# A change to a kernel

A Trainium2 kernel in raw Bass. Each change is traced through the code before it is run; then its result is given, and at the end why.

## The inputs

From the reference program:

~~~python
D_MODEL = 1024
BATCH = 1
SEQ = 128
DEPTH = 2
DEC_BATCH = 1
DEC_SEQ = 512
PAST_LEN = 128
GRID_W = 64
EPS = 1e-6
GLA_HEADS = 4
GLA_DK = 64
GLA_DV = 128
GLA_LOWRANK = 16
GLA_TAU = 16.0
GLA_CHUNK = 64
GLA_QK = GLA_HEADS * GLA_DK
GLA_V = GLA_HEADS * GLA_DV
POOL_GROUPS = 4
POOL_GROUP_DIM = 128
POOL_WINDOWS = (2, 4, 8, 16)
POOL_DIM = POOL_GROUPS * POOL_GROUP_DIM
IN0_DIM = 2 * GLA_QK + 2 * GLA_V + 2 * GLA_LOWRANK + POOL_DIM
MIX0_DIM = GLA_V + POOL_DIM
ATT_HEADS = 16
ATT_KV_HEADS = 4
ATT_HD = 64
ATT_WINDOW = 128
ATT_BLOCK = 128
ROPE_THETA = 10000.0
IN1_DIM = (ATT_HEADS + 2 * ATT_KV_HEADS) * ATT_HD
PEER_HEADS = 8
PEER_NKEYS = 128
PEER_N = PEER_NKEYS * PEER_NKEYS
PEER_QDIM = 256
PEER_HALF = PEER_QDIM // 2
PEER_TOPK = 16
PEER_TOK_BLOCK = 128
kernel_name = 'hybrid_flow_ctx_prefix_step'
~~~

The reference program's inputs, by name, type and shape:

~~~text
x_prompt: float32 [1, 128, 1024]
x_sample: float32 [1, 512, 1024]
state_l0_gla: float32 [1, 2, 4, 64, 128]
cache_l1_k: float32 [1, 128, 4, 64]
cache_l1_v: float32 [1, 128, 4, 64]
c: float32 [1, 1024]
c_ctx: float32 [1024]
l0_w_mod: float32 [1024, 6144]
l0_b_mod: float32 [6144]
l0_norm1: float32 [1024]
l0_w_in: float32 [1024, 2080]
l0_w_alpha_f: float32 [16, 256]
l0_b_alpha_f: float32 [256]
l0_w_alpha_b: float32 [16, 256]
l0_b_alpha_b: float32 [256]
l0_gla_norm: float32 [128]
l0_pool_w: float32 [4, 128, 128]
l0_pool_scale: float32 [512]
l0_w_out: float32 [1024, 1024]
l0_norm2: float32 [1024]
l0_peer_wq: float32 [1024, 2048]
l0_peer_keys: float32 [8, 2, 128, 128]
l0_peer_u: float32 [16384, 1024]
l0_peer_v: float32 [16384, 1024]
l1_w_mod: float32 [1024, 6144]
l1_b_mod: float32 [6144]
l1_norm1: float32 [1024]
l1_w_in: float32 [1024, 1536]
l1_q_norm: float32 [64]
l1_k_norm: float32 [64]
l1_sink: float32 [16]
l1_w_out: float32 [1024, 1024]
l1_norm2: float32 [1024]
l1_peer_wq: float32 [1024, 2048]
l1_peer_keys: float32 [8, 2, 128, 128]
l1_peer_u: float32 [16384, 1024]
l1_peer_v: float32 [16384, 1024]
~~~

## The kernel

This version passes the check below. Parts that the changes do not touch are left out, as marked.

~~~python
from contextlib import ExitStack
import numpy as np
import concourse.bass as bass
from concourse import mybir
F32 = mybir.dt.float32
I32 = mybir.dt.int32
U32 = mybir.dt.uint32
U8 = mybir.dt.uint8
ALU = mybir.AluOpType
ACT = mybir.ActivationFunctionType
AX = mybir.AxisListType
P = 128
D = 1024
DK = D // P
PROMPT_TILES = 1
LATENT_TILES = 4
TILES = PROMPT_TILES + LATENT_TILES
TOK = TILES * P
EPS = 1e-6
# ... lines 20 to 27 left out
QH, KVH, HD = 16, 4, 64
IN1 = (QH + 2 * KVH) * HD
GRID_W = 64
PH, NKEYS, TOPK = 8, 128, 16
SLOTS = PH * TOPK
RING = 8
MODW = 6 * D
# ... lines 35 to 62 left out
    for v, (first, last) in enumerate(((1, 1), (1, 0), (0, 0), (0, 1))):
# ... lines 64 to 73 left out
        src = np.arange(P)[:, None]
# ... lines 75 to 77 left out
def rope_constants():
    half = HD // 2
# ... lines 80 to 86 left out
    shape = (LATENT_TILES, P, HD)
# ... lines 88 to 99 left out
        self.bg, self.fill = None, None
# ... lines 101 to 124 left out
        for sem in self.cleared:
            nc.release_semaphore(sem)
        self.cleared = list(clear)
class Stage:
    def __init__(self, core, tag, units=0, rate=None):
        self.core, self.tag, self.stack, self.sems = core, tag, ExitStack(), []
        self.units = units
        self.rate, self.on_pe, self.lead = rate if rate else (0.0, None, 0)
    def __enter__(self):
        self.stack.__enter__()
        self.base = self.core.fill.goal if self.core.fill else 0
        if self.rate:
            self.core.fill.on_pe = self.on_pe
            self.core.fill.align(self.base + self.lead)
            self.base = self.core.fill.goal
        return self
    def __exit__(self, kind, *e):
        if kind is None and self.sems:
            if self.core.fill:
                self.core.fill.align(self.base + int(self.units * self.rate))
            self.core.meet(self.sems)
        return self.stack.__exit__(kind, *e)
    def tick(self, name, eng, unit):
        if self.core.fill and self.rate:
            self.core.fill.upto(name, eng, self.base + int(unit * self.rate))
    def sb(self, name, shape, dt=F32):
        return self.stack.enter_context(self.core.nc.sbuf_tensor(f"{self.tag}_{name}", shape, dt))
    def ps(self, name, shape):
        return self.stack.enter_context(self.core.nc.psum_tensor(f"{self.tag}_{name}", shape, F32))
    def sem(self, name):
        self.sems.append(self.core.nc.alloc_semaphore(f"{self.tag}_{name}"))
        return self.sems[-1]
class Order:
    def __init__(self, eng, sem):
        self.eng, self.sem, self.n = eng, sem, 0
    def __call__(self, ins):
        ins.then_inc(self.sem, 1)
        self.n += 1
        self.eng.wait_ge(self.sem, self.n)
def broadcast_row(row):
    return row.partition_broadcast(P)
def cond_of(tiles):
    return 0 if tiles[0] < PROMPT_TILES else 1
def modulation_stage(core, layer, tag, silu, chunks, w_slots=2, rate=None, tokens_too=False):
    nc, a, env = core.nc, core.a, core.env
    CH = 512
    with Stage(core, tag, chunks, rate) as s:
        w = s.sb("w", [P, w_slots, DK, CH])
        cond = s.sb("cond", [P, DK, 2])
        gate = s.sb("gate", [P, DK, 2])
# ... lines 175 to 180 left out
        w_in = [s.sem(f"w_in{i}") for i in range(w_slots)]
        stored = s.sem("stored")
        exp_done, dve_order, silu_done = s.sem("exp_done"), s.sem("dve_order"), s.sem("silu_done")
# ... lines 184 to 262 left out
        mm = nc.tensor.matmul(out[lo:lo + 32, :], silu[:, k, :], w[:, k, :], start=(k < 4), stop=(k >= 4))
    return mm
def norm_stage(core, tag, tiles, layer, norm, which, hT, rate=None):
    nc, a, env = core.nc, core.a, core.env
    x, h, ident = env["x"], env["h"], env["ident"]
    conds = sorted({cond_of([t]) for t in tiles})
    row_of = [conds.index(cond_of([t])) for t in tiles]
    NT = len(tiles)
    base = layer * MODW + which * 3 * D
    with Stage(core, tag, NT, rate) as s:
        gain = s.sb("gain", [P, D])
        ma = s.sb("scale", [P, len(conds), D])
        mb = s.sb("shift", [P, len(conds), D])
        ss = s.sb("ss", [P, NT])
        ps = s.ps("ps", [P, 2, D])
        mod_in, sq_done, mean_done, sqrt_done = s.sem("mod_in"), s.sem("sq_done"), s.sem("mean_done"), s.sem("sqrt_done")
        dve_order, act_order, h_done, tr_done, hT_done = (s.sem("dve_order"), s.sem("act_order"), s.sem("h_done"),
                                                          s.sem("tr_done"), s.sem("hT_done"))
        block = core.block
        @block.sync
        def _(sp):
            sp.dma_start(gain[:], broadcast_row(norm)).then_inc(mod_in, 16)
            if tag == "p0_pnorm":
                env["early"].wait_rows(sp, 1, 2)
            for i, c in enumerate(conds):
                sp.dma_start(ma[:, i, :], broadcast_row(env["mods"][c, base + D:base + 2 * D])).then_inc(mod_in, 16)
                sp.dma_start(mb[:, i, :], broadcast_row(env["mods"][c, base:base + D])).then_inc(mod_in, 16)
        @block.scalar
        def _(act):
# ... lines 292 to 296 left out
            sq.then_inc(sq_done, 1)
            act.wait_ge(mean_done, 1)
            nc.scalar.activation(ss[:], ss[:], ACT.Sqrt).then_inc(sqrt_done, 1)
            for i in range(NT):
                act.wait_ge(tr_done, i + 1)
                nc.scalar.activation(hT[:, :, i * P:(i + 1) * P],
                                     ps[:, i % 2, :].rearrange("p (k n) -> p k n", k=DK), ACT.Copy).then_inc(hT_done, 1)
                s.tick("scalar", act, i + 1)
        @block.vector
        def _(dve):
            order = Order(dve, dve_order)
            dve.wait_ge(mod_in, 16 + 32 * len(conds))
            for i in range(len(conds)):
                order(nc.vector.scalar_tensor_tensor(ma[:, i, :], ma[:, i, :], 1.0, gain[:], ALU.add, ALU.mult))
            dve.wait_ge(sq_done, 1)
            nc.vector.tensor_scalar(ss[:], ss[:], 1.0 / D, EPS, ALU.mult, ALU.add).then_inc(mean_done, 1)
            dve.wait_ge(sqrt_done, 1)
            order(nc.vector.reciprocal(ss[:], ss[:]))
            for i, t in enumerate(tiles):
                order(nc.vector.scalar_tensor_tensor(h[:, t, :], x[:, t, :], ss[:, i:i + 1], ma[:, row_of[i], :], ALU.mult, ALU.mult))
                nc.vector.tensor_tensor(h[:, t, :], h[:, t, :], mb[:, row_of[i], :], ALU.add).then_inc(h_done, 1)
                s.tick("vector", dve, i + 1)
        @block.tensor
        def _(pe):
            for i, t in enumerate(tiles):
                pe.wait_ge(h_done, i + 1)
                if i >= 2:
                    pe.wait_ge(hT_done, i - 1)
                for k in range(DK):
                    mm = nc.tensor.transpose(ps[:, i % 2, k * P:(k + 1) * P], h[:, t, k * P:(k + 1) * P], ident[:])
                mm.then_inc(tr_done, 1)
                s.tick("tensor", pe, i + 1)
def projection_stage(core, tag, NT, hT, w_dram, n_out, chunk, out, rate=None):
    nc = core.nc
    n_chunks = n_out // chunk
    rows = out if isinstance(out, list) else [out[:, t, :] for t in range(NT)]
    with Stage(core, tag, n_chunks * NT, rate) as s:
        w = s.sb("w", [P, 2, DK, chunk])
        ps = s.ps("ps", [P, 4, 512])
        w_in = [s.sem(f"w_in{i}") for i in range(2)]
# ... lines 337 to 339 left out
        def _(sp):
            for n in range(n_chunks):
                if n >= 2:
                    sp.wait_ge(mm_done, (n - 1) * NT)
                sp.dma_start(w[:, n % 2].rearrange("p k n -> p (k n)"), w_dram[n]).then_inc(w_in[n % 2], 16)
        @block.tensor
        def _(pe):
            for n in range(n_chunks):
                pe.wait_ge(w_in[n % 2], n // 2 * 16 + 16)
# ... lines 349 to 356 left out
                    s.tick("tensor", pe, i + 1)
        @block.scalar
        def _(act):
            for n in range(n_chunks):
                for t in range(NT):
                    i = n * NT + t
                    act.wait_ge(mm_done, i + 1)
                    nc.scalar.activation(rows[t][:, n * chunk:(n + 1) * chunk], ps[:, i % 4, 0:chunk],
                                         ACT.Copy).then_inc(out_done, 1)
                    s.tick("scalar", act, i + 1)
        @block.vector
        def _(dve):
            for i in range(n_chunks * NT):
# ... lines 370 to 449 stand in the diff
    prompt = cond_of(tiles) == 0
    with Stage(core, tag, NT, rate) as s:
        wz = s.sb("wz", [2 * LOWRANK + 1, 2 * QK])
        zT = s.sb("zT", [2 * LOWRANK + 1, P])
        sixteenth = s.sb("sixteenth", [P, 1])
        u = s.sb("u", [P, 2 * QK])
        kx = s.sb("kx", [P, 2, QK])
        ku = s.sb("ku", [P, 2, QK])
        eb = s.sb("eb", [P, NT, 4])
        cs = s.sb("cs", [P, NT, 4, DV])
        pl, pk, pb, pc, pz = (s.ps(n, [P, 512]) for n in ("pl", "pk", "pb", "pc", "pz"))
        wz_clear, wz_in, st_in, st_out = s.sem("wz_clear"), s.sem("wz_in"), s.sem("st_in"), s.sem("st_out")
# ... lines 462 to 464 left out
        act_order, dve_order = s.sem("act_order"), s.sem("dve_order")
# ... lines 466 to 485 left out
        def _(pe):
            pe.wait_ge(wz_in, 80)
            def decays(t):
                if t:
                    pe.wait_ge(zt_done, t)
                nc.tensor.transpose(pz[0:2 * LOWRANK, 0:P], pr[:, t, Z0:Z0 + 2 * LOWRANK], env["ident"][:]).then_inc(zt_tr, 1)
# ... lines 492 to 526 left out
        def _(act):
            order = Order(act, act_order)
            act.wait_ge(wz_clear, 3)
            def decays(t):
# ... lines 531 to 533 left out
                nc.scalar.activation(zT[0:2 * LOWRANK, :], pz[0:2 * LOWRANK, 0:P], ACT.Copy).then_inc(zt_done, 1)
# ... lines 535 to 584 left out
def gla_stage(core, tag, tiles, which, pr, la, st, mix, rate=None):
    nc, a, env = core.nc, core.a, core.env
    latent = cond_of(tiles) == 1
    HALVES = 2
# ... lines 589 to 593 left out
    with Stage(core, tag, 2 * SUBS, rate) as s:
# ... lines 595 to 604 left out
        ss = s.sb("ss", [P, HEADS0])
        r_of = [qe[:].rearrange("p d l n -> p (d l n)")[:, i * VW:(i + 1) * VW] for i in range(len(which))]
        pd = s.ps("pd", [P, SL * P])
        pt = pd[:, 0:2 * P].rearrange("p (j n) -> p j n", j=2)
        pscore = s.ps("pscore", [P, 2, 512])
        pscore = pscore[:].rearrange("p hh (j n) -> p hh j n", n=P)
        po = s.ps("po", [P, 2, 512])
        po_heads = po[:].rearrange("p b (hf v) -> p hf b v", v=DV)[:, 0:2]
        const_in, gn_in, tr_done, qkT_done, d_mm, e_done, qe_done, ke_done = (
            s.sem(n) for n in ("const_in", "gn_in", "tr_done", "qkT_done", "d_mm", "e_done", "qe_done", "ke_done"))
        score_mm, score_used, o_mm, sq_done, mean_done, sqrt_done, r_exp, r_done, mix_done = (
            s.sem(n) for n in ("score_mm", "score_used", "o_mm", "sq_done", "mean_done", "sqrt_done", "r_exp", "r_done", "mix_done"))
        dve_order = s.sem("dve_order")
        block = core.block
        def place(n):
            i, half = divmod(n, HALVES)
# ... lines 621 to 627 left out
        def _(pe):
            def turn(n):
                t, half = place(n)
                if n:
                    pe.wait_ge(e_done, 2 * n)
                for j in range(2):
                    mm = nc.tensor.transpose(pt[:, j, :], pr[:, t, (2 * j + half) * P:(2 * j + half + 1) * P], env["ident"][:])
                mm.then_inc(tr_done, 1)
            def decays(u):
                n, d = divmod(u, 2)
                t, half = place(n)
# ... lines 639 to 645 left out
            def scores(u, b):
                n, d = divmod(u, 2)
                t, half = place(n)
# ... lines 649 to 675 left out
            def values(n):
                t, half = place(n)
# ... lines 678 to 707 left out
        def _(act):
            def turn(n):
                t, half = place(n)
                act.wait_ge(tr_done, n + 1)
                if n >= 2:
                    act.wait_ge(ke_done, 4 * (n - 1))
                    act.wait_ge(score_mm, 4 * (n - 1))
                nc.scalar.activation(qkT[:, half, :], pt[:, 0, :], ACT.Copy, scale=2 * DKH ** -0.5)
                nc.scalar.activation(qkT[:, 2 + half, :], pt[:, 1, :], ACT.Copy).then_inc(qkT_done, 1)
# ... lines 717 to 823 left out
def pool_stage(core, tag, tiles, which, pr, mix, rate=None):
    nc, a = core.nc, core.a
    NT = len(tiles)
# ... lines 827 to 833 left out
        py = s.ps("py", [P, 2, VW])
# ... lines 835 to 880 left out
def qk_stage(core, tag, tiles, which, pr, qT, kT, vc, rate=None):
    nc, a, env = core.nc, core.a, core.env
    NT = len(which)
# ... lines 884 to 886 left out
    QKH = QH + KVH
    W = QKH * HD
    STEPS = 8
    with Stage(core, tag, STEPS * NT, rate) as s:
        gain = s.sb("gain", [P, 2, HD])
        rope = s.sb("rope", [P, 2, LATENT_TILES, HD])
        kc = s.sb("kc", [P, KVH, HD])
        turn = s.sb("turn", [P, 2, 2, NT, HD])
        sq = s.sb("sq", [P, NT, W])
        ss = s.sb("ss", [P, NT, QKH])
# ... lines 897 to 899 left out
        const_in, stored, sq_done, mean_done, sqrt_done = (s.sem(n) for n in ("const_in", "stored", "sq_done", "mean_done", "sqrt_done"))
        normed, kd_done, q_tr, k_tr, q_done, k_done, dve_order = (
            s.sem(n) for n in ("normed", "kd_done", "q_tr", "k_tr", "q_done", "k_done", "dve_order"))
# ... lines 903 to 1003 left out
                        mm = nc.tensor.transpose(pq[:, j, :], pr[:, which[t], j * P:(j + 1) * P], env["ident"][:])
# ... lines 1005 to 1008 left out
                    mm = nc.tensor.transpose(pk[:, j, :], kd[:, j].rearrange("p u d -> p (u d)"), env["ident"][:])
                mm.then_inc(k_tr, 1)
def attention_stage(core, tag, tiles, which, pr, qT, kT, vc, rows, rate=None):
    nc, a, env = core.nc, core.a, core.env
    NT = len(tiles)
# ... lines 1014 to 1035 left out
        po = s.ps("po", [P, QH, HD])
        const_in, s_mm, max_done, neg_done, exp_done, tr_done, pT_done, o_mm, es_done, row_done, dve_order = (
            s.sem(n) for n in ("const_in", "s_mm", "max_done", "neg_done", "exp_done", "tr_done", "pT_done", "o_mm",
                               "es_done", "row_done", "dve_order"))
# ... lines 1040 to 1063 left out
            def turn(n):
                keys, _ = keys_of(which[n // QH])
                pe.wait_ge(exp_done, n + 1)
                if n >= 2:
                    pe.wait_ge(pT_done, n - 1)
                for j in range(len(keys)):
                    mm = nc.tensor.transpose(ptr[:, n % 2, j, :], sc[:, n % 2, j * P:(j + 1) * P], env["ident"][:])
                mm.then_inc(tr_done, 1)
# ... lines 1072 to 1150 left out
def query_stage(core, tag, NT, layer, hT, qT, keys, keys_in, rate=None, w_slots=4):
    nc, a = core.nc, core.a
    HC = 2 * PH
    tok = NT * P
    with Stage(core, tag, HC, rate) as s:
        w = s.sb("w", [P, w_slots, DK, P])
        pq = s.ps("pq", [P, 2, 512])
        w_in = [s.sem(f"w_in{i}") for i in range(w_slots)]
        q_mm, qT_done = s.sem("q_mm"), s.sem("qT_done")
        block = core.block
        wv = a[f"l{layer}_peer_wq"]
        @block.sync
        def _(sp):
            for n in range(HC):
                if n >= w_slots:
                    sp.wait_ge(q_mm, n - w_slots + 1)
                sp.dma_start(w[:, n % w_slots].rearrange("p k n -> p (k n)"), wv[n]).then_inc(w_in[n % w_slots], 16)
            sp.dma_start(keys[:, 0:HC * NKEYS], a[f"l{layer}_peer_keys"].rearrange("p h n -> p (h n)")).then_inc(keys_in, 16)
            sp.dma_start(keys[:, HC * NKEYS:], a["k_count"]).then_inc(keys_in, 16)
        @block.tensor
        def _(pe):
            for n in range(HC):
                pe.wait_ge(w_in[n % w_slots], n // w_slots * 16 + 16)
                if n >= 2:
                    pe.wait_ge(qT_done, n - 1)
                for k in range(DK):
                    mm = nc.tensor.matmul(pq[:, n % 2, 0:tok], w[:, n % w_slots, k, :], hT[:, k, :], start=(k == 0), stop=(k == DK - 1))
                mm.then_inc(q_mm, 1)
                s.tick("tensor", pe, n + 1)
        @block.scalar
        def _(act):
            for n in range(HC):
                act.wait_ge(q_mm, n + 1)
                nc.scalar.activation(qT[:, n, :], pq[:, n % 2, 0:tok], ACT.Copy).then_inc(qT_done, 1)
                s.tick("scalar", act, n + 1)
        @block.vector
        def _(dve):
            for n in range(HC):
                if rate:
                    dve.wait_ge(q_mm, n + 1)
                s.tick("vector", dve, n + 1)
def select_stage(core, tag, tile, at, qT, keys, keys_in, experts, gates, rate=None):
# ... lines 1193 to 1212 left out
        s_mm, dve_order, shifted, exp_done = (s.sem(n) for n in ("s_mm", "dve_order", "shifted", "exp_done"))
# ... lines 1214 to 1232 left out
            def tick():
                unit[0] += 1
                s.tick("vector", dve, unit[0])
# ... lines 1236 to 1301 left out
class Experts:
# ... lines 1303 to 1308 left out
        self.core, self.goal, self.limit, self.first, self.added, self.ended, self.opened = core, 0, 0, 0, 0, 0, 0
        self.done = {"vector": 0, "scalar": 0, "tensor": 0}
        self.sequence = [(layer, t) for layer in range(2) for t in range(TILES)]
        self.experts = mem.sb("experts", [P, TILES, SLOTS], I32)
        self.gates = mem.sb("gates", [P, TILES, SLOTS])
# ... lines 1314 to 1320 left out
        self.py = mem.stack.enter_context(nc.psum_tensor("sum_rows", [P, D], F32))
# ... lines 1322 to 1327 left out
        self.sum_done, self.order, self.zero_done = new("sum_done"), new("order"), new("zero_done")
        self.row_in = [new(f"row_in{r}") for r in range(RING)]
        self.owners, self.on_pe, self.last_add = [], places_on_pe(4), None
    def own(self, goal):
        for n in range(len(self.owners), goal):
            self.owners.append("tensor" if n % RING in self.on_pe else "vector")
    def gather_all(self):
        core, nc = self.core, self.core.nc
# ... lines 1336 to 1367 left out
        gate = self.gates[:].rearrange("p t k -> p (t k)")[:, bass.ds((rnd - layer * TILES * (SLOTS // RING)) * RING + r, 1)]
# ... lines 1369 to 1426 left out
        core, nc = self.core, self.core.nc
        core.meet()
        with Stage(core, f"g2_{layer}_{c}") as s:
            g_in = s.sem("g_in")
# ... lines 1431 to 1439 left out
    def allow(self, tiles):
        self.limit = tiles * SLOTS
# ... lines 1442 to 1451 left out
        self.added = max(self.added, goal)
# ... lines 1453 to 1455 left out
        layer, t = self.sequence[q]
# ... lines 1457 to 1494 left out
        before = self.owners.count("tensor")
# ... lines 1496 to 1517 left out
    def rounds(self, name, eng, first, last, layer, before, at):
        mine = [r for r in range(RING) if r not in self.on_pe]
        with eng.Fori(first, last) as i:
            def add(r):
# ... lines 1522 to 1540 left out
        before = self.owners.count("tensor")
# ... lines 1542 to 1559 left out
class Early:
    MOD_STEPS, MOD_FIRST, MOD_CH, MOD_CHUNKS = 11, 4, 512, 12
    STEPS = MOD_STEPS + 29
    CH = IN0 // 5
    def __init__(self, core, bg, tiles):
        nc = core.nc
        self.core, self.tiles, self.goal, self.on_pe = core, tiles, 0, None
        self.done = {"vector": 0, "scalar": 0, "tensor": 0}
        flat = bg.ring[:].rearrange("p r n -> p (r n)")
        size, rows = DK * self.CH, DK * P * len(tiles)
        self.hT = flat[:, 0:rows].rearrange("p (k n) -> p k n", k=DK)
        self.w = [flat[:, rows + i * size:rows + (i + 1) * size] for i in range(2)]
        at = rows + 2 * size
        self.gain, self.scale, self.shift = (flat[:, at + i * D:at + (i + 1) * D] for i in range(3))
# ... lines 1574 to 1578 left out
        self.ss, self.ps = bg.wt[:, 0:len(tiles)], bg.py
        new = lambda name: nc.alloc_semaphore(f"early_{name}")
        self.rows_in, self.sq_done, self.mean_done, self.sqrt_done = new("rows_in"), new("sq_done"), new("mean_done"), new("sqrt_done")
        self.order, self.h_done, self.tr_done, self.hT_done = new("order"), new("h_done"), new("tr_done"), new("hT_done")
        self.w_in, self.mm_done, self.out_done = [new(f"w_in{i}") for i in range(2)], new("mm_done"), new("out_done")
# ... lines 1584 to 1586 left out
    def wait_rows(self, sp, *rows):
        for i in rows:
            sp.wait_ge(self.stored[i], 16)
    def mod_step(self, name, eng, n):
        nc, chunks = self.core.nc, self.MOD_CHUNKS - self.MOD_FIRST
        CH = self.MOD_CH
# ... lines 1593 to 1613 left out
        elif n >= 3:
# ... lines 1615 to 1617 left out
            row = self.mod_rows[i // 2][:, i % 2 * CH:(i % 2 + 1) * CH]
            nc.vector.tensor_tensor(row, row, self.ps[0:2, CH:2 * CH], ALU.add).then_inc(self.add_done, 1)
    def load(self):
        core, nc, a = self.core, self.core.nc, self.core.a
        met = 4 * core.meetings
        mods, c = core.env["mods"], cond_of(self.tiles)
        @core.block.gpsimd
        def _(pool):
            pool.wait_ge(core.meeting, met)
            first, chunks, wv = self.MOD_FIRST, self.MOD_CHUNKS - self.MOD_FIRST, a["l0_w_mod"]
# ... lines 1628 to 1652 left out
    def step(self, name, eng, n):
# ... lines 1654 to 1658 left out
        tiles, NT = self.tiles, len(self.tiles)
        if name == "scalar":
# ... lines 1661 to 1663 left out
            elif n == 1:
                eng.wait_ge(self.mean_done, 1)
                nc.scalar.activation(self.ss, self.ss, ACT.Sqrt).then_inc(self.sqrt_done, 1)
            elif 4 <= n < 8:
                i = n - 4
                eng.wait_ge(self.tr_done, i + 1)
                nc.scalar.activation(self.hT[:, :, i * P:(i + 1) * P], self.ps[:].rearrange("p (k n) -> p k n", k=DK),
                                     ACT.Copy).then_inc(self.hT_done, 1)
            elif n >= 9:
# ... lines 1673 to 1675 left out
                nc.scalar.activation(self.pr[:, t, c * self.CH:(c + 1) * self.CH], self.ps[:, i % 2 * 512:i % 2 * 512 + self.CH],
                                     ACT.Copy).then_inc(self.out_done, 1)
        elif name == "vector":
            order = self.ordered
            if n == 1:
                eng.wait_ge(self.rows_in, 48)
                order(eng, nc.vector.scalar_tensor_tensor(self.scale, self.scale, 1.0, self.gain, ALU.add, ALU.mult))
                eng.wait_ge(self.sq_done, NT)
                nc.vector.tensor_scalar(self.ss, self.ss, 1.0 / D, EPS, ALU.mult, ALU.add).then_inc(self.mean_done, 1)
            elif 2 <= n < 6:
                i = n - 2
                if i == 0:
                    eng.wait_ge(self.sqrt_done, 1)
                    order(eng, nc.vector.reciprocal(self.ss, self.ss))
                row = h[:, tiles[i], :]
                order(eng, nc.vector.scalar_tensor_tensor(row, x[:, tiles[i], :], self.ss[:, i:i + 1], self.scale, ALU.mult, ALU.mult))
                nc.vector.tensor_tensor(row, row, self.shift, ALU.add).then_inc(self.h_done, 1)
        else:
            if 3 <= n < 7:
                i = n - 3
                eng.wait_ge(self.h_done, i + 1)
                if i:
                    eng.wait_ge(self.hT_done, i)
                for k in range(DK):
                    mm = nc.tensor.transpose(self.ps[:, k * P:(k + 1) * P], h[:, tiles[i], k * P:(k + 1) * P], self.core.env["ident"][:])
                mm.then_inc(self.tr_done, 1)
            elif 8 <= n < 28:
                i = n - 8
                c, t = divmod(i, NT)
                if t == 0:
                    eng.wait_ge(self.w_in[c % 2], c // 2 * 16 + 16)
                if i < 2:
                    eng.wait_ge(self.hT_done, NT)
# ... lines 1709 to 1734 left out
        core = self.core
# ... lines 1736 to 1738 left out
def layer0_rows(core, tag, tiles, pr, rates):
    NT = len(tiles)
    with Stage(core, f"{tag}_mixh") as t:
        hT = t.sb("hT", [P, DK, NT * P])
# ... lines 1743 to 1751 left out
def layer1_rows(core, tag, tiles, pr, rates):
    a = core.a
    NT = len(tiles)
    with Stage(core, f"{tag}_atth") as t:
        hT = t.sb("hT", [P, DK, NT * P])
        norm_stage(core, f"{tag}_norm", tiles, 1, a["l1_norm1"], 0, hT, rates["norm"])
        projection_stage(core, f"{tag}_in", NT, hT, a["l1_w_in"], IN1, IN1 // 4, pr, rates["in"])
def joined_rows(core, tag, some, some_pr, others, others_pr, rates):
    a = core.a
    tiles = some + others
    NT = len(tiles)
    with Stage(core, f"{tag}_atth") as t:
        hT = t.sb("hT", [P, DK, NT * P])
        norm_stage(core, f"{tag}_norm", tiles, 1, a["l1_norm1"], 0, hT, rates["norm"])
        rows = [some_pr[:, i, :] for i in range(len(some))] + [others_pr[:, i, :] for i in range(len(others))]
# ... lines 1767 to 1822 stand in the diff
    first, others = latents[0], latents[1:]
    mods = nc.dram_tensor("mods", (2, 2 * MODW), F32).ap()
    with ExitStack() as outer:
        meeting = outer.enter_context(nc.semaphore("meeting"))
        core = Core(nc, a, outer.enter_context(nc.Block()), meeting)
        mem = outer.enter_context(Stage(core, "core"))
        env = core.env = {"mods": mods}
        env.update(x=mem.sb("x", [P, TILES, D]), h=mem.sb("h", [P, TILES, D]), ident=mem.sb("ident", [P, P]), fold=mem.sb("fold", [P, 2]))
        bg = Experts(core, mem)
        core.bg = bg
        bg.prepare()
        early = env["early"] = Early(core, bg, latents)
        modulation_stage(core, 0, "mod0", early.silu, early.MOD_FIRST, early.MOD_FIRST, tokens_too=True)
        with Stage(core, "s0_mix") as m:
            pr = early.pr = m.sb("pr", [P, LATENT_TILES, IN0])
            core.fill = early
            early.load()
            bg.gather_all()
            with Stage(core, "p0_mix") as p:
                p_pr, p_la = p.sb("pr", [P, PROMPT_TILES, IN0]), p.sb("la", [P, PROMPT_TILES, 2 * QK])
                layer0_rows(core, "p0", prompt, p_pr, EARLY_RATES)
                layer0_decays(core, "p0", prompt, p_pr, p_la, None, EARLY_RATES)
                layer0_mix(core, "p0", prompt, [0], p_pr, p_la, None, EARLY_RATES)
            first_experts(core, "p0", 0, 0, EARLY_RATES)
            early.finish()
            core.fill = bg
            bg.load_gate(0, 0)
            bg.allow(1)
# ... lines 1851 to 1857 stand in the diff
            bg.load_gate(0, 1)
        other_experts(core, "s0b", latents[1:], 0, 1, REST_RATES)
        with Stage(core, "mod1_c") as m:
            modulation_stage(core, 1, "mod1", m.sb("silu", [P, DK, 32])[:], early.MOD_CHUNKS, 2, (2.5, PE_0, 3))
        with Stage(core, "s1_att") as m:
            pr = m.sb("pr", [P, LATENT_TILES, IN1])
            qT, kT, vc = turned_queries(pr), m.sb("kT", [P, KVH, LATENT_TILES + 1, P]), m.sb("vc", [P, KVH * HD])
            half = LATENT_TILES // 2
            spare = pr[:, half:, :].rearrange("p t n -> p (t n)")
            p_pr = spare[:, 0:IN1].rearrange("p (t n) -> p t n", t=1)
            p_kT = spare[:, IN1:IN1 + KVH * P].rearrange("p (g t n) -> p g t n", g=KVH, t=1)
            bg.finish(half)
            core.meet()
            joined_rows(core, "j1", prompt, p_pr, latents[:half], pr, JOINT_RATES)
            qk_stage(core, "p1_qk", prompt, [0], p_pr, turned_queries(p_pr), p_kT, None, JOINT_RATES["qk"])
# ... lines 1873 to 1879 stand in the diff
            layer1_rows(core, "s1b", latents[half:], pr[:, half:, :], LATENT_RATES)
            qk_stage(core, "s1b_qk", latents, list(range(half, LATENT_TILES)), pr, qT, kT, vc, LATENT_RATES["qk"])
            attention_stage(core, "s1b_attend", latents, [1], pr, qT, kT, vc, env["h"], LATENT_RATES["attend"])
            first_experts(core, "s1b", latents[1], 1, LATENT_RATES)
            bg.finish(TILES)
            bg.load_gate(1, 1)
            bg.allow(8)
            attention_stage(core, "s1c_attend", latents, [2, 3], pr, qT, kT, vc, env["h"], LATENT_RATES["attend"])
        other_experts(core, "s1c", latents[2:], 1, 7, LATENT_RATES)
        q = bg.goal // SLOTS
        bg.finish(q)
        bg.tiles(q + 1, 2 * TILES)
        core.meet()
        store_stage(core)
def store_stage(core):
    a, env = core.a, core.env
    with Stage(core, "store") as s:
        stored = s.sem("stored")
        @core.block.sync
        def _(sp):
            sp.dma_start(a["out_prompt"].rearrange("o p d -> p (o d)"), env["x"][:, 0, :]).then_inc(stored, 16)
            sp.dma_start(a["out_sample"].rearrange("o (t p) d -> p (o t) d", p=P), env["x"][:, 1:TILES, :]).then_inc(stored, 16)
# ... lines 1902 to 1914 left out
def host_arrays(inputs):
    arrays = {n: by_chunks(inputs[n], _STREAMED[n]) if n in _STREAMED else np.ascontiguousarray(inputs[n]) for n in _PLAIN}
    for layer in range(2):
        keys = np.asarray(inputs[f"l{layer}_peer_keys"])
# ... lines 1919 to 1940 left out
    for name, shape in _OUTS.items():
# ... lines 1942 to 1945 left out
~~~

## The check

Each version is built for the chip and then run in the instruction-level simulator with its race detector on. The run must end, and the outputs must be finite and agree with the reference within bounds. A version can fail by a data race, a semaphore race, a deadlock, NaN or inf, wrong values, a read of memory that it has not written, or a refusal by the build. The simulator fills memory that was never written with NaN and refuses most reads of bytes that still belong to an earlier tile.

## Change 1, to the kernel above

~~~diff
--- before.py
+++ after.py
@@ -370,80 +370,132 @@
                 if s.rate:
                     dve.wait_ge(mm_done, i + 1)
                 s.tick("vector", dve, i + 1)
-def output_stage(core, tag, tiles, layer, rows, w_dram, rate=None, w_slots=4, rT=None):
-    nc, env = core.nc, core.env
+def output_norm_stage(core, tag, tiles, layer, rows, hT, room, rate, w_slots=4, free=None):
+    nc, a, env = core.nc, core.a, core.env
     x, ident = env["x"], env["ident"]
     conds = sorted({cond_of([t]) for t in tiles})
+    row_of = [conds.index(cond_of([t])) for t in tiles]
     NT = len(tiles)
     CHUNKS, CH = 4, D // 4
-    base = layer * MODW + 2 * D
-    with Stage(core, tag, 2 * NT, rate) as s:
-        w = s.sb("w", [P, w_slots, DK, CH])
-        g = s.sb("gate", [P, len(conds), D])
-        rT = s.sb("rT", [P, min(2, NT), DK, P]) if rT is None else rT
+    UNITS = CHUNKS + 2
+    gate_at, norm_at = layer * MODW + 2 * D, layer * MODW + 3 * D
+    with Stage(core, tag, UNITS * NT, rate) as s:
+        NC = len(conds)
+        parts = [room[:, i * D:(i + 1) * D] for i in range(room.shape[1] // D)]
+        g, ma = parts[0:NC], parts[NC:2 * NC]
+        if free is None:
+            assert NC == 1
+            mb, gain, more = parts[2:3], parts[3], []
+        else:
+            mb, gain = [free[0], free[1][:, 2, :]], s.sb("gain", [P, D])[:]
+            more = [free[1][:, 0:2, :].rearrange("p t d -> p (t d)"), room[:, 2 * NC * D:(2 * NC + 2) * D]]
+        w_own = s.sb("w", [P, w_slots - len(more), DK, CH])
+        w = [w_own[:, i].rearrange("p k n -> p (k n)") for i in range(w_slots - len(more))] + more
+        ss = s.sb("ss", [P, NT])
         pt = s.ps("pt", [P, D])
         po = s.ps("po", [P, 2, D])
         w_in = [s.sem(f"w_in{i}") for i in range(w_slots)]
-        g_in, tr_done, rT_done = s.sem("g_in"), s.sem("tr_done"), s.sem("rT_done")
+        g_in, tr_done, hT_done = s.sem("g_in"), s.sem("tr_done"), s.sem("hT_done")
         chunk_done, gated, added = s.sem("chunk_done"), s.sem("gated"), s.sem("added")
+        mod_in, sq_done, mean_done, sqrt_done = s.sem("mod_in"), s.sem("sq_done"), s.sem("mean_done"), s.sem("sqrt_done")
+        act_order, dve_order, h_done = s.sem("act_order"), s.sem("dve_order"), s.sem("h_done")
         block = core.block
+        def own(t):
+            return hT[:, :, t * P:(t + 1) * P]
         @block.sync
         def _(sp):
+            w_dram = a[f"l{layer}_w_out"]
             for n in range(CHUNKS):
                 if n >= w_slots:
                     sp.wait_ge(chunk_done, n - w_slots + 1)
-                sp.dma_start(w[:, n % w_slots].rearrange("p k n -> p (k n)"), w_dram[n]).then_inc(w_in[n % w_slots], 16)
-                if n == 0 and tag == "p0_out":
-                    env["early"].wait_rows(sp, 0)
-                if n == 0:
-                    for i, c in enumerate(conds):
-                        sp.dma_start(g[:, i, :], broadcast_row(env["mods"][c, base:base + D])).then_inc(g_in, 16)
+                sp.dma_start(w[n % w_slots], w_dram[n]).then_inc(w_in[n % w_slots], 16)
+            if tag == "p0_out":
+                env["early"].wait_rows(sp, 0, 1, 2)
+            for i, c in enumerate(conds):
+                sp.dma_start(g[i], broadcast_row(env["mods"][c, gate_at:gate_at + D])).then_inc(g_in, 16)
+            sp.dma_start(gain, broadcast_row(a[f"l{layer}_norm2"])).then_inc(mod_in, 16)
+            for i, c in enumerate(conds):
+                sp.dma_start(ma[i], broadcast_row(env["mods"][c, norm_at + D:norm_at + 2 * D])).then_inc(mod_in, 16)
+                sp.dma_start(mb[i], broadcast_row(env["mods"][c, norm_at:norm_at + D])).then_inc(mod_in, 16)
         @block.tensor
         def _(pe):
-            def turn(t):
-                if t:
-                    pe.wait_ge(rT_done, t)
+            def turn(n, src, t):
+                if n:
+                    pe.wait_ge(hT_done, n)
                 for k in range(DK):
-                    mm = nc.tensor.transpose(pt[:, k * P:(k + 1) * P], rows[:, tiles[t], k * P:(k + 1) * P], ident[:])
+                    mm = nc.tensor.transpose(pt[:, k * P:(k + 1) * P], src[:, tiles[t], k * P:(k + 1) * P], ident[:])
                 mm.then_inc(tr_done, 1)
-            turn(0)
+            turn(0, rows, 0)
             for t in range(NT):
                 if t + 1 < NT:
-                    turn(t + 1)
-                pe.wait_ge(rT_done, t + 1)
+                    turn(t + 1, rows, t + 1)
+                pe.wait_ge(hT_done, t + 1)
                 if t >= 2:
-                    pe.wait_ge(gated, t - 1)
+                    pe.wait_ge(gated, 2 * (t - 1))
                 for n in range(CHUNKS):
                     if t == 0:
                         pe.wait_ge(w_in[n % w_slots], n // w_slots * 16 + 16)
                     for k in range(DK):
-                        mm = nc.tensor.matmul(po[:, t % 2, n * CH:(n + 1) * CH], rT[:, t % 2, k, :],
-                                              w[:, n % w_slots, k, :], start=(k == 0), stop=(k == DK - 1))
+                        mm = nc.tensor.matmul(po[:, t % 2, n * CH:(n + 1) * CH], own(t)[:, k, :],
+                                              w[n % w_slots][:, k * CH:(k + 1) * CH], start=(k == 0), stop=(k == DK - 1))
                     mm.then_inc(chunk_done, 1)
-                    if n % 2:
-                        s.tick("tensor", pe, 2 * t + n // 2 + 1)
+                    s.tick("tensor", pe, CHUNKS * t + n + 1)
+            for t in range(NT):
+                pe.wait_ge(h_done, t + 1)
+                turn(NT + t, rows, t)
+                s.tick("tensor", pe, CHUNKS * NT + 2 * t + 2)
         @block.scalar
         def _(act):
+            order = Order(act, act_order)
             for t in range(NT):
                 act.wait_ge(tr_done, t + 1)
-                if t >= 2:
-                    act.wait_ge(chunk_done, (t - 1) * CHUNKS)
-                nc.scalar.activation(rT[:, t % 2], pt[:].rearrange("p (k n) -> p k n", k=DK),
-                                     ACT.Copy).then_inc(rT_done, 1)
-                s.tick("scalar", act, 2 * t + 1)
-                s.tick("scalar", act, 2 * t + 2)
+                nc.scalar.activation(own(t), pt[:].rearrange("p (k n) -> p k n", k=DK), ACT.Copy).then_inc(hT_done, 1)
+                if t:
+                    act.wait_ge(added, t)
+                    order(nc.scalar.activation(rows[:, tiles[t - 1], :], x[:, tiles[t - 1], :], ACT.Square,
+                                               accum_out=ss[:, t - 1:t]))
+                s.tick("scalar", act, CHUNKS * (t + 1))
+            act.wait_ge(added, NT)
+            nc.scalar.activation(rows[:, tiles[-1], :], x[:, tiles[-1], :], ACT.Square, accum_out=ss[:, NT - 1:NT]).then_inc(sq_done, 1)
+            act.wait_ge(mean_done, 1)
+            nc.scalar.activation(ss[:], ss[:], ACT.Sqrt).then_inc(sqrt_done, 1)
+            for t in range(NT):
+                act.wait_ge(tr_done, NT + t + 1)
+                act.wait_ge(chunk_done, CHUNKS * (t + 1))
+                nc.scalar.activation(own(t), pt[:].rearrange("p (k n) -> p k n", k=DK), ACT.Copy).then_inc(hT_done, 1)
+                s.tick("scalar", act, CHUNKS * NT + 2 * t + 2)
         @block.vector
         def _(dve):
-            dve.wait_ge(g_in, 16 * len(conds))
+            order = Order(dve, dve_order)
+            H = D // 2
             for t in range(NT):
-                s.tick("vector", dve, 2 * t + 1)
-                dve.wait_ge(chunk_done, (t + 1) * CHUNKS)
-                old = rows[:, tiles[t], :]
-                nc.vector.tensor_tensor(old, po[:, t % 2, :], g[:, conds.index(cond_of([tiles[t]])), :], ALU.mult).then_inc(gated, 1)
-                dve.wait_ge(gated, t + 1)
+                for half in range(2):
+                    for n in (CHUNKS * t + 2 * half, CHUNKS * t + 2 * half + 1):
+                        dve.wait_ge(chunk_done, n + 1)
+                        if n % 2 == 0:
+                            s.tick("vector", dve, n + 1)
+                    if t == 0 and half == 0:
+                        dve.wait_ge(g_in, 16 * len(conds))
+                    cols = slice(half * H, (half + 1) * H)
+                    nc.vector.tensor_tensor(rows[:, tiles[t], cols], po[:, t % 2, cols], g[row_of[t]][:, cols], ALU.mult
+                                            ).then_inc(gated, 1)
+                    s.tick("vector", dve, CHUNKS * t + 2 * half + 2)
+                dve.wait_ge(gated, 2 * t + 2)
                 xt = x[:, tiles[t], :]
-                nc.vector.tensor_tensor(xt, xt, old, ALU.add).then_inc(added, 1)
-                s.tick("vector", dve, 2 * t + 2)
+                nc.vector.tensor_tensor(xt, xt, rows[:, tiles[t], :], ALU.add).then_inc(added, 1)
+            dve.wait_ge(mod_in, 16 + 32 * len(conds))
+            for i in range(len(conds)):
+                order(nc.vector.scalar_tensor_tensor(ma[i], ma[i], 1.0, gain, ALU.add, ALU.mult))
+            dve.wait_ge(sq_done, 1)
+            nc.vector.tensor_scalar(ss[:], ss[:], 1.0 / D, EPS, ALU.mult, ALU.add).then_inc(mean_done, 1)
+            s.tick("vector", dve, CHUNKS * NT + 1)
+            dve.wait_ge(sqrt_done, 1)
+            order(nc.vector.reciprocal(ss[:], ss[:]))
+            for t in range(NT):
+                row = rows[:, tiles[t], :]
+                order(nc.vector.scalar_tensor_tensor(row, x[:, tiles[t], :], ss[:, t:t + 1], ma[row_of[t]], ALU.mult, ALU.mult))
+                nc.vector.tensor_tensor(row, row, mb[row_of[t]], ALU.add).then_inc(h_done, 1)
+                s.tick("vector", dve, CHUNKS * NT + 2 * t + 2)
 def decay_stage(core, tag, tiles, pr, la, st, wsum_key, rate=None):
     nc, a, env = core.nc, core.a, core.env
     NT = len(tiles)
@@ -1767,56 +1819,49 @@
         projection_stage(core, f"{tag}_in", NT, hT, a["l1_w_in"], IN1, IN1 // 4, rows, rates["in"])
 def turned_queries(pr):
     return pr[:, :, 0:QH * HD].rearrange("p t (j n) -> p t j n", j=QH // 2)
-def queries(core, tag, tiles, layer, qT, keys, keys_in, rates, w_slots=4):
-    a = core.a
+def expert_rooms(stage, NT):
+    rows = NT * 2 * PH * P
+    room = stage.sb("room", [P, rows + 2 * PH * NKEYS + 2 * TOPK])
+    return room[:], room[:, 0:rows].rearrange("p (h n) -> p h n", h=2 * PH), room[:, rows:], stage.sem("keys_in")
+def first_experts(core, tag, tile, layer, rates, out_slots=3, w_slots=4, free=None):
+    bg = core.bg
+    with Stage(core, f"{tag}q") as q:
+        room, qT, keys, keys_in = expert_rooms(q, 1)
+        with Stage(core, f"{tag}_h") as t:
+            hT = t.sb("hT", [P, DK, P]) if free is None else free.rearrange("p (k n) -> p k n", k=DK)
+            output_norm_stage(core, f"{tag}_out", [tile], layer, core.env["h"], hT, room, rates["out"], out_slots)
+            query_stage(core, f"{tag}_query", 1, layer, hT, qT, keys, keys_in, rates["query"], w_slots)
+        select_stage(core, f"{tag}_select", tile, 0, qT, keys, keys_in, bg.experts, bg.gates, rates["select"])
+def other_experts(core, tag, tiles, layer, q0, rates, spare=None):
+    bg = core.bg
     NT = len(tiles)
-    with Stage(core, f"{tag}_h") as t:
-        hT = t.sb("hT", [P, DK, NT * P])
-        norm_stage(core, f"{tag}_pnorm", tiles, layer, a[f"l{layer}_norm2"], 1, hT, rates["norm"])
-        query_stage(core, f"{tag}_query", NT, layer, hT, qT, keys, keys_in, rates["query"], w_slots)
-def first_experts(core, tag, tile, layer, rates, w_slots=4):
-    bg = core.bg
-    output_stage(core, f"{tag}_out", [tile], layer, core.env["h"], core.a[f"l{layer}_w_out"], rates["out"], w_slots)
+    bg.allow(q0 + 1)
     with Stage(core, f"{tag}q") as q:
-        qT, keys, keys_in = q.sb("qT", [P, 2 * PH, P]), q.sb("keys", [P, 2 * PH * NKEYS + 2 * TOPK]), q.sem("keys_in")
-        queries(core, tag, [tile], layer, qT, keys, keys_in, rates, w_slots)
-        select_stage(core, f"{tag}_select", tile, 0, qT, keys, keys_in, bg.experts, bg.gates, rates["select"])
-def other_experts(core, tag, tiles, layer, q0, rates):
-    bg = core.bg
-    bg.allow(q0 + 1)
-    output_stage(core, f"{tag}_out", tiles, layer, core.env["h"], core.a[f"l{layer}_w_out"], rates["out"])
-    with Stage(core, f"{tag}q") as q:
-        qT, keys, keys_in = q.sb("qT", [P, 2 * PH, len(tiles) * P]), q.sb("keys", [P, 2 * PH * NKEYS + 2 * TOPK]), q.sem("keys_in")
-        queries(core, tag, tiles, layer, qT, keys, keys_in, rates)
-        for i, t in enumerate(tiles):
-            select_stage(core, f"{tag}_select{t}", t, i, qT, keys, keys_in, bg.experts, bg.gates, rates["select" if i else "first select"])
-            bg.allow(q0 + 2 + i)
-def joint_experts(core, tag, tiles, layer, q0, rates, spare):
-    bg, a = core.bg, core.a
-    rT = spare[:, 0:len(tiles) * DK * P].rearrange("p (t k n) -> p t k n", t=len(tiles), k=DK)
-    hT = spare[:, 0:len(tiles) * DK * P].rearrange("p (k n) -> p k n", k=DK)
-    bg.allow(q0 + 1)
-    output_stage(core, f"{tag}_out", tiles, layer, core.env["h"], a[f"l{layer}_w_out"], rates["out"], rT=rT)
-    with Stage(core, f"{tag}q") as q:
-        qT, keys, keys_in = q.sb("qT", [P, 2 * PH, len(tiles) * P]), q.sb("keys", [P, 2 * PH * NKEYS + 2 * TOPK]), q.sem("keys_in")
-        norm_stage(core, f"{tag}_pnorm", tiles, layer, a[f"l{layer}_norm2"], 1, hT, rates["norm"])
-        query_stage(core, f"{tag}_query", len(tiles), layer, hT, qT, keys, keys_in, rates["query"])
+        room, qT, keys, keys_in = expert_rooms(q, NT)
+        with Stage(core, f"{tag}_h") as t:
+            if spare is None:
+                hT = t.sb("hT", [P, DK, NT * P])
+            else:
+                hT = spare[:, 0:NT * DK * P].rearrange("p (k n) -> p k n", k=DK)
+            free = None if spare is None else (spare[:, NT * DK * P:], core.env["h"][:, TILES - 3:TILES, :])
+            output_norm_stage(core, f"{tag}_out", tiles, layer, core.env["h"], hT, room, rates["out"], 4, free)
+            query_stage(core, f"{tag}_query", NT, layer, hT, qT, keys, keys_in, rates["query"])
         for i, t in enumerate(tiles):
             select_stage(core, f"{tag}_select{t}", t, i, qT, keys, keys_in, bg.experts, bg.gates, rates["select" if i else "first select"])
             bg.allow(q0 + 2 + i)
 NO_ROWS = dict.fromkeys(("norm", "in", "decay", "gla", "pool", "out", "query", "select", "qk", "attend"))
 PE_0, PE_2, PE_4, PE_5, PE_6, PE_8 = (places_on_pe(n) for n in (0, 2, 4, 5, 6, 8))
 EARLY_RATES = {"norm": (1.0, None, 2), "in": (1.2, None, 1), "decay": (1.0, None, 1), "gla": (1.0, None, 1), "pool": (1.0, None, 1),
-               "out": (0.5, None, 1), "query": (0.0, None, 0), "select": (0.6, None, 1)}
-PROMPT_RATES = {"norm": (3.0, PE_4, 5), "in": (2.0, PE_0, 4), "qk": (0.625, PE_4, 5), "attend": (2.25, PE_5, 3), "out": (3.0, PE_2, 4),
+               "out": (0.5, None, 2), "query": (0.0, None, 0), "select": (0.6, None, 1)}
+PROMPT_RATES = {"norm": (3.0, PE_4, 5), "in": (2.0, PE_0, 4), "qk": (0.625, PE_4, 5), "attend": (2.25, PE_5, 3), "out": (1.5, PE_0, 4),
                 "query": (0.6, PE_0, 2), "select": (2.1, PE_8, 3)}
 FIRST_RATES = {"norm": (2.0, PE_4, 5), "decay": (3.0, PE_4, 3), "gla": (1.6, PE_6, 4), "pool": (2.0, PE_2, 4),
-               "out": (2.0, PE_0, 4), "query": (1.0, PE_0, 2), "select": (0.8, PE_8, 3)}
-REST_RATES = {"norm": (3.0, PE_4, 5), "gla": (2.0, PE_6, 4), "pool": (2.0, PE_2, 4), "out": (3.0, PE_0, 4), "query": (2.0, PE_0, 2),
+               "out": (1.7, PE_0, 3), "query": (1.0, PE_0, 2), "select": (0.8, PE_8, 3)}
+REST_RATES = {"norm": (3.0, PE_4, 5), "gla": (2.0, PE_6, 4), "pool": (2.0, PE_2, 4), "out": (1.3, PE_0, 3), "query": (2.0, PE_0, 2),
               "first select": (1.5, PE_8, 3), "select": (2.1, PE_8, 3)}
-LATENT_RATES = {"norm": (3.0, PE_4, 5), "in": (1.0, PE_0, 4), "qk": (1.125, PE_4, 5), "attend": (2.25, PE_5, 3), "out": (3.0, PE_0, 4),
+LATENT_RATES = {"norm": (3.0, PE_4, 5), "in": (1.0, PE_0, 4), "qk": (1.125, PE_4, 5), "attend": (2.25, PE_5, 3), "out": (1.6, PE_0, 3),
                 "query": (0.9, PE_0, 2), "first select": (2.0, PE_8, 3), "select": (2.1, PE_8, 3)}
-JOINT_RATES = {"norm": (3.0, PE_4, 5), "in": (1.4, PE_0, 4), "qk": (1.125, PE_4, 5), "attend": (2.25, PE_5, 3), "out": (4.0, PE_0, 4),
+JOINT_RATES = {"norm": (3.0, PE_4, 5), "in": (1.4, PE_0, 4), "qk": (1.125, PE_4, 5), "attend": (2.25, PE_5, 3), "out": (1.6, PE_0, 3),
                "query": (0.7, PE_0, 2), "first select": (2.0, PE_8, 3), "select": (2.1, PE_8, 3)}
 def program(nc, a):
     prompt, latents = list(range(PROMPT_TILES)), list(range(PROMPT_TILES, TILES))
@@ -1851,7 +1896,7 @@
             la, st = m.sb("la", [P, LATENT_TILES, 2 * QK]), m.sb("st", [P, 2, LATENT_TILES, 2, DV])
             layer0_decays(core, "s0", latents, pr, la, st, FIRST_RATES)
             layer0_mix(core, "s0a", latents, [0], pr, la, st, FIRST_RATES)
-            first_experts(core, "s0a", first, 0, FIRST_RATES, 3)
+            first_experts(core, "s0a", first, 0, FIRST_RATES, 2, 3, env["h"][:, others[0], :])
             bg.allow(2)
             layer0_mix(core, "s0b", latents, [1, 2, 3], pr, la, st, REST_RATES)
             bg.finish(0)
@@ -1873,7 +1918,7 @@
             qk_stage(core, "s1a_qk", latents, list(range(half)), pr, qT, kT, vc, JOINT_RATES["qk"])
             attention_stage(core, "p1_attend", prompt, [0], p_pr, turned_queries(p_pr), p_kT, None, env["h"], JOINT_RATES["attend"])
             attention_stage(core, "s1a_attend", latents, [0], pr, qT, kT, vc, env["h"], JOINT_RATES["attend"])
-            joint_experts(core, "j1", [0, first], 1, 4, JOINT_RATES, spare)
+            other_experts(core, "j1", [0, first], 1, 4, JOINT_RATES, spare)
             bg.finish(LATENT_TILES)
             bg.load_gate(1, 0)
             bg.allow(TILES + 2)
~~~

### Trace

1. The diff, hunk by hunk.
 - Hunk 1 replaces `output_stage` with `output_norm_stage`: projection, gate, residual, second norm and transposes in one stage. It uses PSUM `pt` and `po`, buffers `room`, `hT`, `w`, `ss`, and new semaphores.
 - Hunk 2 adds `expert_rooms`, one `room` under `qT` and `keys`. It rewrites `first_experts` and `other_experts`, drops `joint_experts`, and retunes the "out" rates.
 - Hunk 3 makes `s0a` use 2 output slots and `h[:, others[0], :]` as `hT`.
 - Hunk 4 sends `j1` through `other_experts` with `spare`.

2. Do the room shapes fit? For NT=1, rows = 2048 and room = 2048+2048+32 = 4128, giving four parts: gate, scale, shift, gain. For NT=3, room = 8224 with eight parts, of which four are used. For `j1`, NC=2, NT=2 and room = 6176: g is parts 0-1, ma parts 2-3, and `room[:, 2 * NC * D:(2 * NC + 2) * D]` is 4096..6144. A weight chunk is 8*256 = 2048, so it fits. `spare` is 2*1536 = 3072: hT takes 2048 and `free[0]` is the remaining 1024. All in bounds.

3. PSUM: `pt` takes 2 banks, `po` 4, and `sum_rows` 2, which makes 8 and fits. Chunks are 256 columns, so two share a bank. Chunk 1's start clears the bits of finished chunk 0 only, which the Trainium skill's PSUM page says leaves the data alone. The vector engine waits for both chunks of a half (512 columns, one bank) before reading, so PE is then in another bank. At t=2, `pe.wait_ge(gated, 2 * (t - 1))` waits for 2, both halves of tile 0, before reusing `po[:, 0]`.

4. Does `pt` reuse hold? `turn(n)` waits `hT_done >= n`. With NT=3: turn(1) waits 1, turn(2) waits 2, turn(3) waits 3, turn(5) waits 5. Scalar copies come in that order, one increment each. The second-pass copy into `own(t)` waits `chunk_done >= 4*(t+1)`, after the matmuls that read it. No overlap.

5. Can the new scalar wait deadlock? At t=1 scalar copies tile 1 and increments `hT_done` to 2, and only then waits `added >= 1`. Tile 0's four chunks need hT_done 1 and turn(1), and PE issues them before turn(2). At t=2 the wait for added 2 follows the copy that releases tile 2. For the final pass, PE waits `h_done`, which needs `sqrt_done` and `sq_done`; scalar reaches these after added NT. No cycle.

6. Weight slots: NT=1 with 2 or 3 slots reloads after `chunk_done, n - w_slots + 1`. For 2 slots, n=2 waits 1 and n=3 waits 2. PE waits 32 on the second use. Every NT>1 call passes 4 slots, so later tiles keep their weights. `w_in[n]` has one transfer in flight at a time, because the reload follows consumption.

7. `p0_out` now waits `wait_rows(sp, 0, 1, 2)` before the gate transfers, so vector blocks on `g_in` until the early rows are stored. Are those early steps already issued? The preceding stages raise the goal: norm lead 2 plus 1, input lead 1 plus 6, decay 2, then gla and pool, which passes MOD_STEPS = 11. The vector line stands behind steps already issued, so the rows can arrive.

8. Ordering of `rows` and `ss`. The Square writes `rows[tiles[t-1]]` only after `added >= t`, so the addition has finished reading. Columns of `ss` are ordered by `act_order`, the last by `sq_done`; vector then scales, scalar takes Sqrt after `mean_done`, and reciprocal follows `sqrt_done`. The scaled row is awaited before the shift is added, and PE transposes after `h_done`. `ma` is scaled in place after `mod_in` reaches 16+32*NC, all of its transfers. Operand legality holds: Square has SBUF input and output, and each vector gate product has one PSUM input.

9. `room` holds modulation rows, then query results and keys. Both stages end with `core.meet`, so the `keys` transfers of `query_stage` come after the last modulation read. `keys_in` belongs to the enclosing stage `q` and survives to select.

10. Space: the core holds roughly 126 KiB if the ring row is 2048 wide. `s0b` adds 32.1+12+32 KiB with the mixing buffers closed; `s0a` adds about 48 for `pr`, `la`, `st`, then 16+16. Both are near 207 KiB or less, though the exact total cannot be formed.

11. `s0a` uses `h[2]` as hT. The early normalised row there was transposed long before, and `layer0_mix` `s0b` writes it afresh later, after the stage's meet. Clean.

12. `j1` puts weights in `h` tiles 2 and 3 and the latent shift in tile 4. Are they live? Foreground use: joined rows wrote h[2], and its transposes were met; `s1b` norm rewrites h[3], h[4] after `bg.finish(LATENT_TILES)`. Background use: `bg.finish(half)` completes tiles 0 to 2 of layer 0. Stage rates then add about 150 (norm 14, input 20, qk and attention the rest), so tiles 3 or 4 may still be in progress. If the expert rounds read `h[:, t]`, the transfers into h[3] and h[4] would race with them. The lines that read operands there (1336 to 1367, 1369 to 1426) are left out. The printed lines show `experts`, `gates`, the ring and `sum_rows`, and do not show a read of `h`. This stays open.

13. Weighing: semaphore counts, PSUM banks and space close in the printed code. The riskiest new access is step 12's write of `h` tiles 3 and 4 during `j1`; no printed line closes it fully, and none shows a conflicting read. The nearest guard is `bg.finish(half)`, which covers only tiles up to 2. A failure would most likely appear as a data race there. The forecast leans to a pass, with that doubt large.

Verdict before the run: it passes the check (chance of passing: 57 in 100).

### Result

The version deadlocked.

~~~text
DeadlockException: Deadlock detected!
simulate(): machine quiescent with 5 timeline(s) still parked — deadlock:
  Core 0: DVE waits for ACT, ACT waits for PE, PE waits for DVE.
  The program has branches, so an instruction said to be still to come may never run.
  Core 0: DVE is stuck at I-8437 (EventSemaphore, just before kernel.py:1408): experts_wt_done (Sem107) is 45 and must be >= 46. ACT I-8370 (Activation, kernel.py:1421) would add 1, but comes 4 instructions after I-8365, where ACT is stuck; 1002 more instructions would add to it.
  Core 0: ACT is stuck at I-8365 (EventSemaphore, just before kernel.py:465): s0a_out_tr_done (Sem189) is 1 and must be >= 2. PE I-8331 (Matmult, kernel.py:426) would add 1, but comes 8 instructions after I-8323, where PE is stuck.
  Core 0: PE is stuck at I-8323 (EventSemaphore, just before kernel.py:426): s0a_out_h_done (Sem200) is 0 and must be >= 1. DVE I-8444 (TensorTensor, kernel.py:497) would add 1, but comes 4 instructions after I-8437, where DVE is stuck.
  Core 0: SP is stuck at I-8477 (ISA, kernel.py:124): meeting (Sem100) is 61 and must be >= 64. ACT I-8463 (Drain, just before kernel.py:1418) would add 1, but comes 12 instructions after I-8365, where ACT is stuck; 186 more instructions would add to it.
  Core 0: PL is stuck at I-458 (RegisterMove, just before kernel.py:1395): experts_used5 (Sem114) is 6 and must be >= 7. PE I-8990 (Matmult, kernel.py:1430) would add 1, but comes 176 instructions after I-8323, where PE is stuck; 125 more instructions would add to it.
~~~

## Trying a fix

The vector engine is parked before line 1408 with `experts_wt_done` at 45 of 46; scalar is parked with `s0a_out_tr_done` at 1 of 2, and PE with `s0a_out_h_done` at 0 of 1. In `s0a_out` NT is 1. Vector calls `s.tick("vector", dve, CHUNKS * NT + 1)`, unit 5, before its reciprocal and shift. Scalar has ticked only unit 4 and ticks 6 behind the second `tr_done`. At rate 1.7 unit 5 ends two expert places after unit 4, int(8.5) against int(6.8), so vector needs a weight which scalar issues only after PE's transpose, itself behind vector's `h_done`. The added vector tick set this off. Scalar must tick unit 5 after its Sqrt. PE likewise jumps from 4 to 6 behind `h_done`; a tile end at unit 5 would likely need it, so it ticks there too. Step 5 left the ticks out of its search for cycles.

~~~diff
--- before.py
+++ after.py
@@ -441,4 +441,5 @@
                     mm.then_inc(chunk_done, 1)
                     s.tick("tensor", pe, CHUNKS * t + n + 1)
+            s.tick("tensor", pe, CHUNKS * NT + 1)
             for t in range(NT):
                 pe.wait_ge(h_done, t + 1)
@@ -460,4 +461,5 @@
             act.wait_ge(mean_done, 1)
             nc.scalar.activation(ss[:], ss[:], ACT.Sqrt).then_inc(sqrt_done, 1)
+            s.tick("scalar", act, CHUNKS * NT + 1)
             for t in range(NT):
                 act.wait_ge(tr_done, NT + t + 1)
~~~

All three engines now issue unit 5 before any wait of the second transposes. Vector reaches it through `sq_done`, scalar only after its Sqrt has released `sqrt_done`, and PE after its last matmul, so the foreground adds no return edge. Semaphore counts of the stage and space stay as they were. The risk left is a fault that the deadlock hid, chiefly the transfers into `h` tiles 3 and 4 during `j1`, or a left-out rule of the expert rounds. A pass is likelier. Chance of passing: 82 in 100.

The patched version passed the check.

The pass confirms that ticking scalar and PE at unit 5 ahead of the waits on `tr_done` and `h_done` removes the deadlock; the patched version was not run on a chip. The scalar tick cures the edge that the message names. The PE tick rests, as the cause says with "likely", on left-out tile-end lines, and neither hunk was run alone. The fused stage and its rates stay; the two engines' background share to unit 5 now precedes those waits.

## Why change 1 failed

The rule, from code and message: work an engine ticks into must not need another engine's share that is queued behind a wait which leads back, directly or through a third engine, to the first engine's later work. Before the change, `norm_stage` ticked vector only after the tile's `h_done` increment. A chip would hang too: engines issue in program order and these waits cannot be met, the unsatisfiable dependencies the Trainium skill's hang page lists.

The trace in hindsight. Step 5 failed. It closed with "No cycle." after following only `hT_done`, `added`, `sq_done`, `sqrt_done` and `h_done`, as if ticks were empty. Ticks issue background work, and `Early.step` shows in print that one engine's steps wait on another's. Listing the tick units between the stage's waits would have shown the gap. In the `norm_stage` call that this replaces, scalar and tensor ticked to vector's unit i + 1 before any wait on vector's later work.

Step 7 did consider ticks, but only for `p0_out`. There the rate 0.5 gives int(2.0) = int(2.5) = 2, so unit 5 adds nothing; at 1.7 it adds two. Step 1 recorded the new rates as merely "retunes" and no step multiplied them out.

Step 12's doubt about `h` tiles in `j1` was not the fault: the patched version keeps those writes and passed the race detector, which settles nothing for a chip. Step 13 carried step 5's error on: it took the semaphore counts as closed and expected a failure to be a data race in `j1`, where the run deadlocked earlier, in `s0a_out`.

To carry over. When a change fuses stages whose engines interleave background work by ticks, compute each engine's tick goal at every foreground wait, and check that no engine ticks into work that needs a share which a peer issues only behind a wait that depends on that engine's later work.
